# A change to a kernel

A Trainium2 kernel in Tile. Each change is traced through the code before it is run; then its result is given, and at the end why.

## The inputs

From the reference program:

~~~python
D_MODEL = 1024
BATCH = 1
SEQ = 1024
DEPTH = 2
GRID_W = 64
CTX_LEN = 256
HD = 64
D_A = D_MODEL // 2
D_B = D_MODEL - D_A
H_A = D_A // (2 * HD)
H_B = D_B // HD
QBLK = 128
WIN_R = 8
WIN_C = 16
ROPE_THETA = 10000.0
D_RNN = D_MODEL
N_RG_BLOCKS = 8
RG_BW = D_RNN // N_RG_BLOCKS
RG_C = 8.0
CONV_RNN = 4
D_FF = ((8 * D_MODEL // 3 + 127) // 128) * 128
CONV_FFN = 3
N_EVEN = (DEPTH + 1) // 2
N_ODD = DEPTH // 2
DEEPNORM_ALPHA = (2 * DEPTH) ** 0.25
DEEPNORM_BETA = (8 * DEPTH) ** -0.25
NORM_EPS = 1e-5
kernel_name = 'hybrid_diffattn_natten_rglru_dit'
_drawn_inputs = setup_inputs
def setup_inputs(seed: int = 0) -> dict:
    key = jax.random.key(seed)
    keys = list(jax.random.split(key, 40))
    f32 = jnp.float32
    def nrm(shape, scale):
        return jax.random.normal(keys.pop(), shape, f32) * scale
    u = jax.random.uniform(keys.pop(), (N_ODD, 2, D_RNN), f32, 0.81, 0.998)
    s = u ** (1.0 / RG_C)
    beta = DEEPNORM_BETA
    return {
        'x': nrm((BATCH, SEQ, D_MODEL), 1.0),
        'c': nrm((BATCH, D_MODEL), 1.0),
        'ctx': nrm((BATCH, CTX_LEN, D_MODEL), 1.0),
        'c_ctx': nrm((D_MODEL,), 1.0),
        'ada_w': nrm((DEPTH, D_MODEL, 6 * D_MODEL), 0.5 * D_MODEL ** -0.5),
        'ada_b': nrm((DEPTH, 6 * D_MODEL), 0.01),
        'ln1_g': 1.0 + nrm((DEPTH, D_MODEL), 0.02),
        'ln1_b': nrm((DEPTH, D_MODEL), 0.02),
        'ln2_g': 1.0 + nrm((DEPTH, D_MODEL), 0.02),
        'ln2_b': nrm((DEPTH, D_MODEL), 0.02),
        'ffn_w_up': nrm((DEPTH, D_MODEL, 2 * D_FF), D_MODEL ** -0.5),
        'ffn_conv_w': nrm((DEPTH, CONV_FFN, 2 * D_FF), CONV_FFN ** -0.5),
        'ffn_conv_b': nrm((DEPTH, 2 * D_FF), 0.01),
        'ffn_w_down': nrm((DEPTH, D_FF, D_MODEL), beta * D_FF ** -0.5),
        'att_w_in': nrm((N_EVEN, D_MODEL, 3 * (D_A + D_B)), D_MODEL ** -0.5),
        'att_w_out': nrm((N_EVEN, D_A + D_B, D_MODEL), beta * (D_A + D_B) ** -0.5),
        'diff_lq1': nrm((N_EVEN, HD), 0.1),
        'diff_lk1': nrm((N_EVEN, HD), 0.1),
        'diff_lq2': nrm((N_EVEN, HD), 0.1),
        'diff_lk2': nrm((N_EVEN, HD), 0.1),
        'diff_subln_g': 1.0 + nrm((N_EVEN, 2 * HD), 0.02),
        'na_rpb': nrm((N_EVEN, H_B, 2 * WIN_R - 1, 2 * WIN_C - 1), 0.02),
        'rnn_w_in': nrm((N_ODD, D_MODEL, 2 * D_RNN), D_MODEL ** -0.5),
        'rnn_conv_w': nrm((N_ODD, CONV_RNN, D_RNN), CONV_RNN ** -0.5),
        'rnn_conv_b': nrm((N_ODD, D_RNN), 0.01),
        'rg_a_param': jnp.log(s) - jnp.log1p(-s),
        'rg_wa': nrm((N_ODD, 2, N_RG_BLOCKS, RG_BW, RG_BW), RG_BW ** -0.5),
        'rg_ba': nrm((N_ODD, 2, N_RG_BLOCKS, RG_BW), 0.01),
        'rg_wx': nrm((N_ODD, 2, N_RG_BLOCKS, RG_BW, RG_BW), RG_BW ** -0.5),
        'rg_bx': nrm((N_ODD, 2, N_RG_BLOCKS, RG_BW), 0.01),
        'rnn_w_out': nrm((N_ODD, D_RNN, D_MODEL), beta * D_RNN ** -0.5),
    }
def setup_inputs(seed=0):
    import zlib
    import numpy as np
    out = dict(_drawn_inputs(seed))
    spreads = {}
    factors = {'ctx': 3.754,
     'ada_b': 5.01,
     'ffn_conv_b': 34.593,
     'diff_lq1': 8.0,
     'diff_lk1': 8.0,
     'diff_lq2': 8.0,
     'diff_lk2': 8.0,
     'diff_subln_g': 52.436,
     'na_rpb': 64.0,
     'rnn_conv_b': 8.0,
     'rg_ba': 64.0,
     'rg_bx': 64.0}
    for name, (base, spread) in spreads.items():
        noise = np.random.default_rng([zlib.crc32(name.encode()), seed]).standard_normal(out[name].shape)
        drawn = base * np.exp(spread * noise) if base else spread * noise
        out[name] = jnp.asarray(drawn.astype(out[name].dtype))
    for name, factor in factors.items():
        out[name] = (out[name] * factor).astype(out[name].dtype)
    return out
~~~

## The kernel

This version passes the check below. Parts that the changes do not touch are left out, as marked.

~~~python
from contextlib import ExitStack
import numpy as np
import concourse.bass as bass
import concourse.tile as tile
from concourse import mybir
F32 = mybir.dt.float32
F32R = mybir.dt.float32r
AF = mybir.ActivationFunctionType
ALU = mybir.AluOpType
AX = mybir.AxisListType
PSUM = bass.MemoryType.PSUM
DRAM = bass.MemoryType.DRAM
P = 128
D = 1024
KD = D // P
TL = 1024
TC = 256
T = TL + TC
NT = T // P
NTL = TL // P
GW = 64
DFF = 2816
KF = DFF // P
ALPHA = float(np.float32((2 * 2) ** 0.25))
EPS = 1e-5
LAM0 = 0.8 - 0.6
NEG = -1e30
CHUNKS = ((0, 512), (512, 512), (1024, 256))
LCHUNKS = CHUNKS[:2]
# ... lines 30 to 33 left out
C_RC = C_FC + 352
C_RG = C_RC + 40
# ... lines 36 to 52 stand in the diff
        return es.enter_context(self.tc.tile_pool(name=name, bufs=bufs, space=space, reuse_waits="tile"))
    def ld(self, out, in_):
        return self.nc.sync.dma_start(out=out, in_=in_)
# ... lines 56 to 69 stand in the diff
        mm(out, a[0], b[1], start=False, stop=False)
        mm(out, a[1], b[0], start=False, stop=last)
    def bcast_row(self, tile_, row):
        self.ld(tile_, row.to_broadcast([P, row.shape[-1]]))
    def setup(self):
        nc, c, a = self.nc, self.const, self.a
        self.ident = c.tile([P, P], F32, name="ident")
        self.ld(self.ident, a["ident"])
        self.cv = c.tile([P, C_END], F32, name="cv")
        self.ld(self.cv, a["cv"])
        self.sel = c.tile([5, 2 + 2 * P], F32, name="sel")
# ... lines 81 to 83 left out
        self.modc = [c.tile([P, 6, KD, 2], F32, name=f"modc{l}") for l in range(2)]
# ... lines 85 to 88 left out
        self.s4 = c.tile([P, KD, 4], F32R, name="s4")
# ... lines 90 to 93 left out
    def lnv(self, l, which):
        return self.cv[:, C_LN + (l * 4 + which) * 8:C_LN + (l * 4 + which) * 8 + 8]
    def fold(self, i, l_ln, ln, l_mod, sh, sc):
        nc = self.nc
        g = self.lnv(l_ln, ln).unsqueeze(2).to_broadcast([P, KD, 2])
        b = self.lnv(l_ln, ln + 1).unsqueeze(2).to_broadcast([P, KD, 2])
        m = self.modc[l_mod]
# ... lines 101 to 237 stand in the diff
            lp = pool.tile([P, 2, 64], F32, name="lp")
            nc.vector.tensor_mul(lp, lq[:, 0:2], lq[:, 2:4])
            ls = pool.tile([P, 2], F32, name="ls")
            nc.vector.tensor_reduce(ls, lp, axis=AX.X, op=ALU.add)
# ... lines 242 to 246 left out
            self.bcast_row(gv, a["subln"])
            nc.vector.tensor_scalar_mul(gv, gv, 1.0 - LAM0)
# ... lines 249 to 263 stand in the diff
                    else:
# ... lines 265 to 271 stand in the diff
                rr = pool.tile([P, 2], F32, name="rr", tag="rr", bufs=4)
                nc.vector.reciprocal(rr, ss)
                cf = pool.tile([P, 1], F32, name="cf", tag="cf", bufs=4)
                nc.vector.scalar_tensor_tensor(cf, ss[:, 0:1], rr[:, 1:2], nlam,
                                               op0=ALU.mult, op1=ALU.mult)
                p0, p1 = pr
                nc.vector.scalar_tensor_tensor(p0[:, :n], p1[:, :n], cf, p0[:, :n],
                                               op0=ALU.mult, op1=ALU.add)
                return p0, rr
            def back(h, b, p0, rr):
                v = heads[h][1]
                nk, kb0 = (NT, 0) if b < NTL else (2, NTL)
                wT = pool.tile([P, NT, P], F32, name="wT", tag="wT", bufs=2)
                for g0 in range(0, nk, 4):
                    gn = min(4, nk - g0)
                    pt = ps_t.tile([P, 4, P], F32, name="pt", tag="pt")
# ... lines 288 to 291 left out
                po = ps_t.tile([P, 4, P], F32, name="pt", tag="pt")[:, 0]
# ... lines 293 to 310 left out
    def turn_out(self, pool, psum, o, blk):
        nc = self.nc
        st = pool.tile([P, NT, P], F32, name="st", tag="st", bufs=1)
        for g0 in range(0, NT, 4):
            gn = min(4, NT - g0)
            ot = psum.tile([P, 4, P], F32, name="pt", tag="pt")
            for i in range(gn):
                nc.tensor.transpose(ot[:, i], o[:, g0 + i], self.ident)
            nc.scalar.copy(st[:, g0:g0 + gn], ot[:, :gn])
        self.ld(self.att_s[blk], st.rearrange("p t c -> p (t c)"))
    def pipeline(self, items, front, back, lag):
        got = {}
        for i in range(len(items) + lag):
            if i < len(items):
# ... lines 325 to 355 stand in the diff
            def front(pr, j, m):
                if j == 0 and m == 0:
                    load(pr)
                parts, _, bt, bi = heads[pr]
                kr0, nr = window(j)
                c0 = 768 - nr * GW
                ps = ps_s.tile([P, 1024], F32, name="ps", tag="ps")
                if nr:
                    n1 = 512 - c0
# ... lines 365 to 367 left out
                if nr:
                    b_ = bi[m] if nr == 9 else bt[m][:, kr0 - 2 * j + 7:kr0 - 2 * j + 7 + nr]
# ... lines 370 to 377 left out
            def back(pr, j, m, p, ss):
# ... lines 379 to 381 left out
                    outs["po"] = ps_o.tile([P, P], F32, name="po", tag="po")
# ... lines 383 to 392 left out
                for grp in ([blks] if blks else []) + [ctxb]:
                    pt = ps_t.tile([P, 4, P], F32, name="pt", tag="pt")
# ... lines 395 to 402 left out
                hs = slice(m * 64, m * 64 + 64)
# ... lines 404 to 407 left out
                if m == 1 and j == NT - 1:
                    self.turn_out(pool, ps_t, o, 4 + pr)
            self.pipeline([(pr, j, m) for pr in range(4) for j in range(NT) for m in range(2)],
                          front, back, LAG_N)
    def gates(self, pool, psum, l, which, n):
        nc = self.nc
        rows = pool.tile([5, D], F32, name="g_rows")
        self.ld(rows, self.gate_s[l, which])
        out = []
# ... lines 417 to 423 stand in the diff
            out.append(g)
        return out
    def ln_vecs(self, pool, l, which):
        out = []
        for i in range(2):
            t_ = pool.tile([P, D], F32, name=f"lnv{i}")
# ... lines 430 to 436 stand in the diff
            nc.vector.bn_stats(st[:, i], y[:, i * 512:i * 512 + 512])
        mv = pool.tile([P, nc.vector.BN_AGGR_DIM], F32, name="mv", tag="mv", bufs=2)
        nc.vector.bn_aggr(mv, st)
        rs = pool.tile([P, 1], F32, name="rs", tag="rs", bufs=2)
        nc.gpsimd.tensor_scalar_add(rs, mv[:, 1:2], EPS)
        nc.gpsimd.tensor_tensor(rs, rs, self.mhalf, op=ALU.pow)
        nc.vector.tensor_scalar(y, y, mv[:, 0:1], rs, op0=ALU.subtract, op1=ALU.mult)
        if x_out is not None:
            xn = pool.tile([P, D], F32, name="xn", tag="xn", bufs=2)
# ... lines 446 to 452 stand in the diff
            for g in range(2):
                pt = psum.tile([P, 4, P], F32, name="pt", tag="pt")
                for i in range(4):
                    k = g * 4 + i
                    nc.tensor.transpose(pt[:, i], y[:, k * P:(k + 1) * P], self.ident)
                for i in range(4):
                    k = g * 4 + i
                    if i % 2:
                        nc.scalar.activation(m[:, k], pt[:, i], AF.Identity, scale=A[:, k, s:s + 1],
                                             bias=B[:, k, s:s + 1])
# ... lines 463 to 510 stand in the diff
                    for t0, t1 in spans:
                        nc.vector.scalar_tensor_tensor(c[:, t0 + 1:t1], u[:, t0:t1 - 1], cvw[:, 0:1],
                                                       c[:, t0 + 1:t1], op0=ALU.mult, op1=ALU.add)
                        nc.vector.scalar_tensor_tensor(c[:, t0:t1 - 1], u[:, t0 + 1:t1], cvw[:, 2:3],
                                                       c[:, t0:t1 - 1], op0=ALU.mult, op1=ALU.add)
                    cs.append(c)
                g = pool.tile([P, n], F32, name="g", tag="g", bufs=2)
# ... lines 518 to 572 stand in the diff
            nc.vector.tensor_scalar_mul(z, ap, -1.0)
# ... lines 574 to 585 left out
            nc.vector.scalar_tensor_tensor(z, ac, 2.0, z, op0=ALU.mult, op1=ALU.add)
            nc.vector.tensor_scalar_mul(pcf, z, 8.0)
# ... lines 588 to 597 stand in the diff
                for t0, t1 in ((0, TL), (TL, T)):
                    for tap, sh in ((0, -2), (1, -1), (3, 1)):
                        lo, hi = max(t0, t0 - sh), min(t1, t1 - sh)
                        nc.vector.scalar_tensor_tensor(x[:, lo:hi], px[:, lo + sh:hi + sh],
                                                       rc[:, tap:tap + 1], x[:, lo:hi],
# ... lines 603 to 611 stand in the diff
                        pg = ps_g.tile([P, T], F32, name="pg", tag="pg")
                        for c0, cn in CHUNKS:
                            self.mm3(pg[:, c0:c0 + cn], (gh[:, 2 * d + ty], gl[:, 2 * d + ty]),
                                     (xh[:, c0:c0 + cn], xl[:, c0:c0 + cn]))
                        s_ = big(f"{tag}{d}", 1)
                        col = C_RG + bc + d * 8 + n
                        nc.scalar.activation(s_, pg, AF.Sigmoid, bias=self.cv[:, col:col + 1])
                        lst.append(s_)
                aa, tm, rr = [], [], []
                for d in range(2):
                    i = d * 8 + n
                    t_ = big("tm", 2)
# ... lines 624 to 630 left out
                for d in range(2):
# ... lines 632 to 635 left out
                    if d == 0:
                        scan(r[:, TL:T], sa[d][:, TL:T], sx[d][:, TL:T], 0.0,
                             op0=ALU.mult, op1=ALU.add)
                        scan(r[:, :TL], sa[d][:, :TL], sx[d][:, :TL], r[:, T - 1:T],
                             op0=ALU.mult, op1=ALU.add)
                    else:
                        rev = lambda ap_, t0, t1: ap_[:, t0:t1][:, ::-1]
                        scan(rev(r, TL, T), rev(sa[d], TL, T), rev(sx[d], TL, T), 0.0,
                             op0=ALU.mult, op1=ALU.add)
                        scan(rev(r, 0, TL), rev(sa[d], 0, TL), rev(sx[d], 0, TL), r[:, TL:TL + 1],
                             op0=ALU.mult, op1=ALU.add)
# ... lines 647 to 669 stand in the diff
def _chan(v):
    v = v.reshape(-1, v.shape[-1] // P, P)
    return v.reshape(-1, P).T
def _layout(inp):
# ... lines 674 to 678 left out
    o["xT"] = np.ascontiguousarray(x.T.reshape(KD, P, T).transpose(1, 0, 2))
    cc = np.stack([f["c"][0], f["c_ctx"]], -1)
    o["cc"] = np.ascontiguousarray(cc.reshape(KD, P, 2).transpose(1, 0, 2))
    aw = f["ada_w"].reshape(2, KD, P, 12, 512)
    o["ada_w"] = np.ascontiguousarray(aw.transpose(0, 3, 1, 2, 4))
    o["ada_b"] = np.ascontiguousarray(f["ada_b"].reshape(2, 12, 512))
    w = f["att_w_in"][0]
    qk = np.concatenate([w[:, 0:1024], w[:, 1536:2560]], 1)
# ... lines 687 to 697 stand in the diff
    ln = np.stack([np.stack([f["ln1_g"][l], f["ln1_b"][l], f["ln2_g"][l], f["ln2_b"][l]])
                   for l in range(2)])
    o["lnv"] = np.ascontiguousarray(ln.reshape(8, D))
    fc = np.concatenate([f["ffn_conv_w"], f["ffn_conv_b"][:, None]], 1)
    fc = fc.reshape(2, 4, 44, P).transpose(0, 2, 1, 3).reshape(2 * 44 * 4, P).T
    rc = np.concatenate([f["rnn_conv_w"][0], f["rnn_conv_b"]], 0)
    rc = rc.reshape(5, KD, P).transpose(1, 0, 2).reshape(40, P).T
    rgp = np.concatenate([_chan(f["rg_a_param"][0]), f["rg_ba"][0].reshape(16, P).T,
# ... lines 706 to 715 left out
    c0 = np.clip(np.arange(GW) - 8, 0, GW - 16)[:, None]
    cm = np.where((ck >= c0) & (ck < c0 + 16), 0.0, NEG).astype(np.float32)
    o["colmask"] = np.ascontiguousarray(np.concatenate([cm, cm], 0))
    o["ident"] = np.eye(P, dtype=np.float32)
    sel = np.zeros((5, 2 + 2 * P), np.float32)
# ... lines 721 to 725 left out
    t_ = np.arange(TL)
# ... lines 727 to 731 left out
    o["cos"] = np.ascontiguousarray(np.tile(np.cos(ang), (2, 1)))
    o["sin"] = np.ascontiguousarray(np.tile(np.sin(ang) * sign, (2, 1)))
# ... lines 734 to 748 left out
~~~

## The check

Each version is built for the chip and then run in the instruction-level simulator with its race detector on. The run must end, and the outputs must be finite and agree with the reference within bounds. A version can fail by a data race, a semaphore race, a deadlock, NaN or inf, wrong values, a read of memory that it has not written, or a refusal by the build. The simulator fills memory that was never written with NaN and refuses most reads of bytes that still belong to an earlier tile. Tile gives a tile its slot at its first write; tiles of one tag take their slots in the order in which the code first writes them, while other ready work may be reordered; a deadlock over slots is found when the kernel is built.

## Change 1, to the kernel above

~~~diff
--- before.py
+++ after.py
@@ -36,17 +36,15 @@
 C_END = C_RG + 48
 class Kernel:
     def __init__(self, nc, tc, es, a):
-        self.nc, self.tc, self.a = nc, tc, a
-        self.const = es.enter_context(tc.tile_pool(name="const", bufs=1))
-        self.dram = es.enter_context(tc.tile_pool(name="dram", bufs=1, space=DRAM))
-        d = self.dram
+        self.nc, self.tc, self.a, self.es = nc, tc, a, es
+        self.const = self.pool(es, "const", 1)
+        self.ring = self.pool(es, "ring", 3)
+        d = es.enter_context(tc.tile_pool(name="dram", bufs=1, space=DRAM))
         self.qk_s = [d.tile([P, T], F32, name=f"qk_s{i}", tag=f"qk_s{i}") for i in range(16)]
         self.v_s = d.tile([NT, P, D], F32, name="v_s", tag="v_s")
         self.att_s = d.tile([KD, P, T], F32, name="att_s", tag="att_s")
         self.g_s = d.tile([KF, P, T], F32, name="g_s", tag="g_s")
-        self.h_s = [d.tile([NT, P, KD, P], F32, name=f"h_s{i}", tag=f"h_s{i}") for i in range(3)]
         self.x_s = [d.tile([NT, P, D], F32, name=f"x_s{i}", tag=f"x_s{i}") for i in range(3)]
-        self.y_s = d.tile([NT, P, 512], F32, name="y_s", tag="y_s")
         self.r_s = d.tile([KD, P, TL], F32, name="r_s", tag="r_s")
         self.gate_s = d.tile([2, 2, 5, D], F32, name="gate_s", tag="gate_s")
     def pool(self, es, name, bufs, space=bass.MemoryType.SB):
@@ -56,14 +54,15 @@
     def split(self, raw, h, l, sub=None):
         self.nc.scalar.copy(h, raw)
         (sub or self.nc.vector).tensor_sub(l, raw, h.bitcast(F32))
-    def load_split(self, pool, src, shape, tag, rbufs, bufs, sub=None, rtag=None):
-        rtag = rtag or tag + "r"
-        raw = pool.tile(shape, F32, name=rtag, tag=rtag, bufs=rbufs)
+    def load_split(self, pool, src, shape, tag, rbufs, bufs, sub=None):
+        raw = pool.tile(shape, F32, name=tag + "r", tag=tag + "r", bufs=rbufs)
         h = pool.tile(shape, F32R, name=tag + "h", tag=tag + "h", bufs=bufs)
         l = pool.tile(shape, F32R, name=tag + "l", tag=tag + "l", bufs=bufs)
         self.ld(raw, src)
         self.split(raw, h, l, sub)
         return h, l
+    def weight(self, src, shape=(P, KD, P)):
+        return self.load_split(self.ring, src, list(shape), "w", 3, 3, self.nc.gpsimd)
     def mm3(self, out, a, b, first=True, last=True):
         mm = self.nc.tensor.matmul
         mm(out, a[0], b[0], start=first, stop=False)
@@ -101,137 +100,137 @@
         nc.vector.tensor_mul(self.modA[i], m[:, sc], g)
         nc.vector.tensor_mul(self.modB[i], m[:, sc], b)
         nc.vector.tensor_add(self.modB[i], self.modB[i], m[:, sh])
-    def ada_chunk(self, pool, psum, l, ch):
+    def ada(self, pool, psum, l, parts, halves=None):
         nc = self.nc
-        po = psum.tile([P, 512], F32, name="ada_po", tag="ada")
+        jobs = [(p, h) for h in range(2) for p in parts] if halves else [(p, None) for p in parts]
+        for part, hf in jobs:
+            hs = (0, 1) if hf is None else (hf,)
+            n = len(hs)
+            po = [psum.tile([P, 512], F32, name="ada_po", tag="ada") for _ in hs]
+            for k in range(KD):
+                src = self.a["ada_w"][l, 2 * part + hs[0]:2 * part + hs[0] + n, k]
+                w = self.weight(src.rearrange("c p n -> p c n"), (P, n, 512))
+                for i in range(n):
+                    for j in range(2):
+                        nc.tensor.matmul(po[i][0:4], self.s4[:, k], w[j][:, i],
+                                         start=k == 0 and j == 0, stop=k == KD - 1 and j == 1)
+            for i, half in enumerate(hs):
+                rows = pool.tile([5, 512], F32, name="ada_rows", tag="ada_rows", bufs=2)
+                self.ld(rows[4:5], self.a["ada_b"][l, 2 * part + half:2 * part + half + 1])
+                nc.scalar.copy(rows[0:4], po[i][0:4])
+                if part in (2, 5):
+                    self.ld(self.gate_s[l, part // 3, :, half * 512:half * 512 + 512], rows)
+                    continue
+                pc = psum.tile([P, 512], F32, name="ada_po", tag="ada")
+                for j in range(4):
+                    nc.tensor.matmul(pc[:, 2 * j:2 * j + 2], rows[:, j * P:(j + 1) * P],
+                                     self.sel[:, 0:2], start=True, stop=True)
+                dst = self.modc[l][:, part, half * 4:half * 4 + 4].rearrange("p a b -> p (a b)")
+                if part in (1, 4):
+                    nc.vector.tensor_scalar_add(dst, pc[:, 0:8], 1.0)
+                else:
+                    nc.vector.tensor_copy(dst, pc[:, 0:8])
+    def alloc_h(self, es):
+        pool = self.pool(es, "h", 1)
+        self.hh = pool.tile([P, KD, T], F32R, name="hh")
+        self.hl = pool.tile([P, KD, T], F32R, name="hl")
+    def block(self, out, w, c0, cn):
         for k in range(KD):
-            wh, wl = self.load_split(pool, self.a["ada_w"][l, ch, k], [P, 512], "adaw", 4, 2)
-            nc.tensor.matmul(po[0:4], self.s4[:, k], wh, start=k == 0, stop=False)
-            nc.tensor.matmul(po[0:4], self.s4[:, k], wl, start=False, stop=k == KD - 1)
-        rows = pool.tile([5, 512], F32, name="ada_rows", tag="ada_rows", bufs=2)
-        self.ld(rows[4:5], self.a["ada_b"][l, ch:ch + 1])
-        nc.scalar.copy(rows[0:4], po[0:4])
-        part, half = ch // 2, ch % 2
-        if part in (2, 5):
-            self.ld(self.gate_s[l, part // 3, :, half * 512:half * 512 + 512], rows)
-            return
-        pc = psum.tile([P, 512], F32, name="ada_pc", tag="ada")
-        for j in range(4):
-            nc.tensor.matmul(pc[:, 2 * j:2 * j + 2], rows[:, j * P:(j + 1) * P],
-                             self.sel[:, 0:2], start=True, stop=True)
-        dst = self.modc[l][:, part, half * 4:half * 4 + 4].rearrange("p a b -> p (a b)")
-        if part in (1, 4):
-            nc.vector.tensor_scalar_add(dst, pc[:, 0:8], 1.0)
-        else:
-            nc.vector.tensor_copy(dst, pc[:, 0:8])
-    def alloc_h(self, pool):
-        hh = pool.tile([P, KD, T], F32R, name="hh")
-        hl = pool.tile([P, KD, T], F32R, name="hl")
-        return hh, hl
-    def load_h(self, pool, hh, hl, src, n=NT):
-        for t in range(n):
-            raw = pool.tile([P, KD, P], F32, name="h_raw", tag="h_raw", bufs=3)
-            self.ld(raw, src[t])
-            sl = slice(t * P, (t + 1) * P)
-            self.split(raw, hh[:, :, sl], hl[:, :, sl])
-    def block(self, out, wh, wl, hh, hl, chunks):
-        for c0, cn in chunks:
-            for k in range(KD):
-                self.mm3(out[:, c0:c0 + cn], (wh[:, k], wl[:, k]),
-                         (hh[:, k, c0:c0 + cn], hl[:, k, c0:c0 + cn]),
-                         first=k == 0, last=k == KD - 1)
+            self.mm3(out, (w[0][:, k], w[1][:, k]),
+                     (self.hh[:, k, c0:c0 + cn], self.hl[:, k, c0:c0 + cn]), k == 0, k == KD - 1)
     def qkv(self):
         nc, a = self.nc, self.a
         with ExitStack() as es:
             pool = self.pool(es, "qkv", 1)
-            mmp = self.pool(es, "qkv_ps", 3, PSUM)
-            adp = self.pool(es, "ada_ps", 2, PSUM)
-            for ch in range(4):
-                self.ada_chunk(pool, adp, 0, ch)
-            hh, hl = self.alloc_h(pool)
-            m = self.modc[0]
-            for k in range(KD):
-                xr = pool.tile([P, T], F32, name="x_raw", tag="x_raw", bufs=2)
-                self.ld(xr, a["xT"][:, k])
-                for s, (t0, t1) in enumerate(((0, TL), (TL, T))):
-                    nc.vector.tensor_scalar(xr[:, t0:t1], xr[:, t0:t1], m[:, 1, k, s:s + 1],
-                                            m[:, 0, k, s:s + 1], op0=ALU.mult, op1=ALU.add)
-                self.split(xr, hh[:, k], hl[:, k])
-            cos = pool.tile([P, TL], F32, name="cos")
-            sin = pool.tile([P, TL], F32, name="sin")
-            self.ld(cos, a["cos"])
-            self.ld(sin, a["sin"])
-            rest = [(0, ch) for ch in range(4, 12)] + [(1, ch) for ch in range(12)]
-            def some_ada(n):
-                for _ in range(n):
-                    if rest:
-                        self.ada_chunk(pool, adp, *rest.pop(0))
-            shuf = [(i + 16) % 32 for i in range(32)]
-            for i in (0, 4, 8, 12, 1, 5, 9, 13, 2, 6, 10, 14, 3, 7, 11, 15):
-                wh, wl = self.load_split(pool, a["w_qk"][i], [P, KD, P], "w", 2, 2, nc.gpsimd)
-                q = pool.tile([P, T], F32, name="q", tag="q", bufs=2)
-                scale = 0.125 if i // 4 in (0, 2) else 1.0
-                for c0, cn in CHUNKS:
-                    ps = mmp.tile([P, 512], F32, name="mm", tag="mm", bufs=5)
+            mmp = self.pool(es, "qkv_ps", 4, PSUM)
+            adp = self.pool(es, "ada_ps", 1, PSUM)
+            hh, hl, m = self.hh, self.hl, self.modc[0]
+            self.ada(pool, adp, 0, (0, 1), True)
+            with ExitStack() as es1:
+                vp = self.pool(es1, "vproj", 1)
+                for k in range(KD):
+                    for s, (t0, t1) in enumerate(((0, TL), (TL, T))):
+                        xr = self.ring.tile([P, t1 - t0], F32, name="x_raw", tag="wr")
+                        self.ld(xr, a["xT"][:, k, t0:t1])
+                        nc.vector.tensor_scalar(xr, xr, m[:, 1, k, s:s + 1], m[:, 0, k, s:s + 1],
+                                                op0=ALU.mult, op1=ALU.add)
+                        self.split(xr, hh[:, k, t0:t1], hl[:, k, t0:t1])
+                for half in range(2):
+                    wv = []
                     for k in range(KD):
-                        self.mm3(ps[:, :cn], (wh[:, k], wl[:, k]),
-                                 (hh[:, k, c0:c0 + cn], hl[:, k, c0:c0 + cn]), k == 0, k == KD - 1)
-                    nc.scalar.mul(q[:, c0:c0 + cn], ps[:, :cn], scale)
-                if i < 8:
-                    rot = pool.tile([P, TL], F32, name="rot", tag="rot")
-                    nc.vector.stream_shuffle(rot, q[:, :TL], shuf)
-                    nc.vector.tensor_mul(rot, rot, sin)
-                    nc.gpsimd.tensor_mul(q[:, :TL], q[:, :TL], cos)
-                    nc.vector.tensor_add(q[:, :TL], q[:, :TL], rot)
-                self.ld(self.qk_s[i], q)
-                some_ada(1)
-            for half in range(2):
-                wv = [self.load_split(pool, a["w_v"][half, k], [P, 512], f"wv{k}", 4, 1, nc.gpsimd, "wvr")
-                      for k in range(KD)]
-                for t in range(NT):
-                    ps = mmp.tile([P, 512], F32, name="mm", tag="mm", bufs=5)
-                    for k in range(KD):
+                        raw = self.ring.tile([P, 512], F32, name="wvr", tag="wr")
+                        h = vp.tile([P, 512], F32R, name="wvh", tag=f"wvh{k}")
+                        lo = vp.tile([P, 512], F32R, name="wvl", tag=f"wvl{k}")
+                        self.ld(raw, a["w_v"][half, k])
+                        self.split(raw, h, lo, nc.gpsimd)
+                        wv.append((h, lo))
+                    for t in range(NT):
+                        ps = mmp.tile([P, 512], F32, name="mm", tag="mm")
                         sl = slice(t * P, (t + 1) * P)
-                        self.mm3(ps, (hh[:, k, sl], hl[:, k, sl]), wv[k], k == 0, k == KD - 1)
-                    v = pool.tile([P, 512], F32, name="v", tag="v", bufs=2)
-                    nc.scalar.copy(v, ps)
-                    self.ld(self.v_s[t, :, half * 512:half * 512 + 512], v)
-                some_ada(2)
-            some_ada(len(rest))
+                        for k in range(KD):
+                            self.mm3(ps, (hh[:, k, sl], hl[:, k, sl]), wv[k], k == 0, k == KD - 1)
+                        v = vp.tile([P, 512], F32, name="v", tag="v", bufs=2)
+                        nc.scalar.copy(v, ps)
+                        self.ld(self.v_s[t, :, half * 512:half * 512 + 512], v)
+            with ExitStack() as es1:
+                qp = self.pool(es1, "qkproj", 1)
+                cos = qp.tile([P, TL], F32, name="cos")
+                sin = qp.tile([P, TL], F32, name="sin")
+                self.ld(cos, a["cos"])
+                self.ld(sin, a["sin"])
+                shuf = [(i + 16) % 32 for i in range(32)]
+                for n, i in enumerate((0, 4, 1, 5, 2, 6, 3, 7, 8, 12, 9, 13, 10, 14, 11, 15)):
+                    w = self.weight(a["w_qk"][i])
+                    q = qp.tile([P, T], F32, name="q", tag="q", bufs=2)
+                    scale = 0.125 if i // 4 in (0, 2) else 1.0
+                    for c0, cn in CHUNKS:
+                        ps = mmp.tile([P, 512], F32, name="mm", tag="mm")
+                        self.block(ps[:, :cn], w, c0, cn)
+                        nc.scalar.mul(q[:, c0:c0 + cn], ps[:, :cn], scale)
+                    if i < 8:
+                        rot = qp.tile([P, TL], F32, name="rot", tag="rot")
+                        nc.vector.stream_shuffle(rot, q[:, :TL], shuf)
+                        nc.vector.tensor_mul(rot, rot, sin)
+                        nc.gpsimd.tensor_mul(q[:, :TL], q[:, :TL], cos)
+                        nc.vector.tensor_add(q[:, :TL], q[:, :TL], rot)
+                    self.ld(self.qk_s[i], q)
+                    if n in (3, 6, 9):
+                        self.ada(pool, adp, 0, (1 + n // 3,), True)
             self.fold(0, 0, 0, 0, 3, 4)
-            self.fold(1, 0, 2, 1, 0, 1)
-            self.fold(2, 1, 0, 1, 3, 4)
-    def qk_parts(self, pool, iq, ik, m):
+    def heads(self, n):
         nc = self.nc
-        rows = slice(m * 64, m * 64 + 64)
-        qr = pool.tile([P, T], F32, name="qr", tag="qr", bufs=2)
-        kr = pool.tile([P, T], F32, name="kr", tag="kr", bufs=2)
-        for t_, i in ((qr, iq), (kr, ik)):
-            self.ld(t_[0:64], self.qk_s[i][rows])
-            self.ld(t_[64:128], self.qk_s[i][rows])
-        qs = pool.tile([P, T], F32R, name="qs", tag=f"qs{m}", bufs=2)
-        kh = pool.tile([P, T], F32R, name="kh", tag=f"kh{m}", bufs=2)
-        kl = pool.tile([P, T], F32R, name="kl", tag=f"kl{m}", bufs=2)
-        nc.vector.tensor_copy(qs, qr)
-        nc.gpsimd.tensor_sub(qs[64:128], qr[64:128], qs[64:128].bitcast(F32))
-        nc.vector.tensor_copy(kh, kr)
-        nc.gpsimd.tensor_sub(kl, kr, kh.bitcast(F32))
-        return qs, kh, kl
-    def load_v(self, pool, hb):
-        v = pool.tile([P, NT, P], F32, name="v", tag="v", bufs=2)
-        self.ld(v, self.v_s[:, :, hb * P:(hb + 1) * P].rearrange("t p e -> p t e"))
-        return v
+        pool = self.sets[n % 2]
+        iq, ik = (n, 4 + n) if n < 4 else (4 + n, 8 + n)
+        parts = []
+        for m in range(2):
+            rows = slice(m * 64, m * 64 + 64)
+            qr = pool.tile([P, T], F32, name="qr", tag="qr")
+            kr = pool.tile([P, T], F32, name="kr", tag="kr")
+            for t_, i in ((qr, iq), (kr, ik)):
+                self.ld(t_[0:64], self.qk_s[i][rows])
+                self.ld(t_[64:128], self.qk_s[i][rows])
+            qs = pool.tile([P, T], F32R, name="qs", tag=f"qs{m}")
+            kh = pool.tile([P, T], F32R, name="kh", tag=f"kh{m}")
+            kl = pool.tile([P, T], F32R, name="kl", tag=f"kl{m}")
+            nc.vector.tensor_copy(qs, qr)
+            nc.gpsimd.tensor_sub(qs[64:128], qr[64:128], qs[64:128].bitcast(F32))
+            nc.vector.tensor_copy(kh, kr)
+            nc.gpsimd.tensor_sub(kl, kr, kh.bitcast(F32))
+            parts.append((qs, kh, kl))
+        v = pool.tile([P, NT, P], F32, name="v", tag="v")
+        self.ld(v, self.v_s[:, :, n * P:(n + 1) * P].rearrange("t p e -> p t e"))
+        return parts, v
     def scores(self, out, parts, tq, k0, n):
         qs, kh, kl = parts
         mm = self.nc.tensor.matmul
         q = qs[:, tq:tq + P]
         mm(out, q, kh[:, k0:k0 + n], start=True, stop=False)
         mm(out, q, kl[:, k0:k0 + n], start=False, stop=True)
-    def diff_attention(self):
+    def diff_attention(self, ps_s0):
         nc, a = self.nc, self.a
         with ExitStack() as es:
             pool = self.pool(es, "datt", 1)
-            ps_s = self.pool(es, "d_s", 1, PSUM)
+            ps_s = (ps_s0, self.pool(es, "d_s1", 1, PSUM))
             ps_t = self.pool(es, "d_t", 2, PSUM)
             lq = pool.tile([P, 4, 64], F32, name="lq")
             self.ld(lq, a["lqk"].unsqueeze(0).to_broadcast([P, 4, 64]))
@@ -249,15 +248,14 @@
             heads, outs = {}, {}
             def front(h, b):
                 if b == 0:
-                    heads[h] = ([self.qk_parts(pool, h, 4 + h, m) for m in range(2)],
-                                self.load_v(pool, h))
+                    heads[h] = self.heads(h)
                 parts = heads[h][0]
                 n = T if b < NTL else TC
                 nm = pool.tile([P, 2], F32, name="nm", tag="nm", bufs=4)
                 ss = pool.tile([P, 2], F32, name="ss", tag="ss", bufs=4)
                 pr = []
                 for m in range(2):
-                    ps = ps_s.tile([P, T], F32, name="ps", tag=f"ps{m}")
+                    ps = ps_s[m].tile([P, T], F32, name="ps", tag="ps")
                     if b < NTL:
                         for c0, cn in CHUNKS:
                             self.scores(ps[:, c0:c0 + cn], parts[m], b * P, c0, cn)
@@ -265,7 +263,7 @@
                         self.scores(ps[:, :TC], parts[m], b * P, TL, TC)
                     nc.vector.tensor_reduce(nm[:, m:m + 1], ps[:, :n], axis=AX.X, op=ALU.max,
                                             negate=True)
-                    p = pool.tile([P, T], F32, name="p", tag=f"p{m}", bufs=3)
+                    p = pool.tile([P, T], F32, name="p", tag=f"p{m}", bufs=2)
                     nc.scalar.activation(p[:, :n], ps[:, :n], AF.Exp, bias=nm[:, m:m + 1],
                                          accum_out=ss[:, m:m + 1])
                     pr.append(p)
@@ -325,31 +323,31 @@
                 got[i] = front(*items[i])
             if i >= lag:
                 back(*items[i - lag], *got.pop(i - lag))
-    def nat_attention(self):
+    def nat_attention(self, bpool):
         nc, a = self.nc, self.a
         with ExitStack() as es:
             pool = self.pool(es, "natt", 1)
             ps_s = self.pool(es, "n_s", 2, PSUM)
             ps_t = self.pool(es, "n_t", 3, PSUM)
             ps_o = self.pool(es, "n_o", 1, PSUM)
-            cm = pool.tile([P, GW], F32, name="cm")
+            cm = bpool.tile([P, GW], F32, name="cm")
             self.ld(cm, a["colmask"])
             heads = {}
             outs = {}
             def load(pr):
-                parts = [self.qk_parts(pool, 8 + pr, 12 + pr, m) for m in range(2)]
+                parts, v = self.heads(4 + pr)
                 bt, bi = [], []
                 for m in range(2):
-                    b_ = pool.tile([P, 15, GW], F32, name="bt", tag=f"bt{m}", bufs=2)
+                    b_ = bpool.tile([P, 15, GW], F32, name="bt", tag=f"bt{m}", bufs=2)
                     self.ld(b_, a["rpb"][2 * pr + m])
                     nc.gpsimd.tensor_add(b_, b_, cm.unsqueeze(1).to_broadcast([P, 15, GW]))
-                    i_ = pool.tile([P, 9, GW], F32, name="bi", tag=f"bi{m}", bufs=2)
+                    i_ = bpool.tile([P, 9, GW], F32, name="bi", tag=f"bi{m}", bufs=2)
                     nc.vector.tensor_copy(i_, b_[:, 3:12])
                     nc.gpsimd.tensor_scalar_add(i_[0:64, 8], i_[0:64, 8], NEG)
                     nc.gpsimd.tensor_scalar_add(i_[64:128, 0], i_[64:128, 0], NEG)
                     bt.append(b_)
                     bi.append(i_)
-                heads[pr] = parts, self.load_v(pool, 4 + pr), bt, bi
+                heads[pr] = parts, v, bt, bi
             def window(j):
                 kr0 = min(max(2 * j - 4, 0), 8)
                 return kr0, (9 if 2 <= j <= 5 else 8) if j < NTL else 0
@@ -417,7 +415,7 @@
         for s in range(n):
             g = pool.tile([P, D], F32, name=f"g{s}")
             for half in range(2):
-                ps = psum.tile([P, 512], F32, name="g_ps", tag="o")
+                ps = psum.tile([P, 512], F32, name="g_ps", tag="pt")
                 nc.tensor.matmul(ps, self.sel[:, 2 + s * P:2 + (s + 1) * P],
                                  rows[:, half * 512:half * 512 + 512], start=True, stop=True)
                 nc.scalar.copy(g[:, half * 512:half * 512 + 512], ps)
@@ -430,7 +428,7 @@
             self.bcast_row(t_, self.a["lnv"][l * 4 + which * 2 + i:l * 4 + which * 2 + i + 1])
             out.append(t_)
         return out
-    def ln_tile(self, pool, psum, y, t, gb, x_out, fold, h_out):
+    def ln_tile(self, pool, psum, y, t, gb, x_out, fold):
         nc = self.nc
         st = pool.tile([P, 2, nc.vector.BN_STATS_DIM], F32, name="st", tag="st", bufs=2)
         for i in range(2):
@@ -446,7 +444,7 @@
             nc.gpsimd.tensor_mul(xn, y, gb[0])
             nc.gpsimd.tensor_add(xn, xn, gb[1])
             self.ld(x_out, xn)
-        if h_out is not None:
+        if fold is not None:
             s = 0 if t < NTL else 1
             A, B = self.modA[fold], self.modB[fold]
             m = pool.tile([P, KD, P], F32, name="m", tag="m", bufs=2)
@@ -463,48 +461,66 @@
                     else:
                         nc.vector.tensor_scalar(m[:, k], pt[:, i], A[:, k, s:s + 1],
                                                 B[:, k, s:s + 1], op0=ALU.mult, op1=ALU.add)
-            self.ld(h_out, m)
-    def mix_out(self, src, w, nt, l, x_in, x_out, fold, h_out):
+            sl = slice(t * P, (t + 1) * P)
+            self.split(m, self.hh[:, :, sl], self.hl[:, :, sl])
+    def proj_ln(self, src, w, nk, l, which, nt, x_in, x_out, nx, fold, sizes):
         nc = self.nc
         with ExitStack() as es:
-            pool = self.pool(es, "mo", 1)
-            ps_o = self.pool(es, "mo_o", 4, PSUM)
-            ps_t = self.pool(es, "mo_t", 4, PSUM)
-            wo = [self.load_split(pool, w[:, k], [P, D], f"wo{k}", 2, 1, nc.gpsimd, "wor") for k in range(KD)]
-            gt = self.gates(pool, ps_o, l, 0, 1 + (nt > NTL))
-            gb = self.ln_vecs(pool, l, 0)
-            for t in range(nt):
-                ah, al = self.load_split(pool, src[:, :, t * P:(t + 1) * P].rearrange("k p t -> p k t"),
-                                         [P, KD, P], "at", 2, 2)
-                x = pool.tile([P, D], F32, name="x", tag="x", bufs=2)
-                self.ld(x, x_in[t])
-                y = pool.tile([P, D], F32, name="y", tag="y", bufs=2)
-                for half in range(2):
+            pool = self.pool(es, "pj", 1)
+            ps_o = self.pool(es, "pj_o", 7, PSUM)
+            ps_t = self.pool(es, "pj_t", 1, PSUM)
+            units = [(t, half) for t in range(nt) for half in range(2)]
+            gt = gb = None
+            ys = {}
+            for size in sizes:
+                group, units = units[:size], units[size:]
+                t0, t1 = group[0][0], group[-1][0] + 1
+                n = (t1 - t0) * P
+                acc = [ps_o.tile([P, 512], F32, name="o", tag="o") for _ in group]
+                for k in range(nk):
+                    wh, wl = self.weight(w[k], (P, D))
+                    ar = pool.tile([P, 512], F32, name="ar", tag="ar", bufs=3)
+                    ah = pool.tile([P, 512], F32R, name="ah", tag="ah", bufs=3)
+                    al = pool.tile([P, 512], F32R, name="al", tag="al", bufs=3)
+                    self.ld(ar[:, :n], src[k, :, t0 * P:t1 * P])
+                    self.split(ar[:, :n], ah[:, :n], al[:, :n])
+                    for (t, half), o in zip(group, acc):
+                        ts = slice((t - t0) * P, (t - t0 + 1) * P)
+                        hs = slice(half * 512, half * 512 + 512)
+                        self.mm3(o, (ah[:, ts], al[:, ts]), (wh[:, hs], wl[:, hs]),
+                                 k == 0, k == nk - 1)
+                if gt is None:
+                    gt = self.gates(pool, ps_t, l, which, 1 + (nt > NTL))
+                    gb = self.ln_vecs(pool, l, which)
+                for (t, half), o in zip(group, acc):
                     hs = slice(half * 512, half * 512 + 512)
-                    ps = ps_o.tile([P, 512], F32, name="o", tag="o")
-                    for k in range(KD):
-                        self.mm3(ps, (ah[:, k], al[:, k]), (wo[k][0][:, hs], wo[k][1][:, hs]),
-                                 k == 0, k == KD - 1)
-                    nc.vector.tensor_mul(y[:, hs], ps, gt[t >= NTL][:, hs])
-                nc.vector.scalar_tensor_tensor(y, x, ALPHA, y, op0=ALU.mult, op1=ALU.add)
-                self.ln_tile(pool, ps_t, y, t, gb, x_out[t], fold, h_out[t])
-    def ffn_up(self, l, src, nt):
+                    if half == 0:
+                        ys[t] = pool.tile([P, D], F32, name="y", tag="y", bufs=3)
+                    y = ys[t]
+                    nc.vector.tensor_mul(y[:, hs], o, gt[t >= NTL][:, hs])
+                    if half == 1:
+                        x = pool.tile([P, D], F32, name="x", tag="x", bufs=2)
+                        self.ld(x, x_in[t])
+                        nc.vector.scalar_tensor_tensor(y, x, ALPHA, y, op0=ALU.mult, op1=ALU.add)
+                        self.ln_tile(pool, ps_t, ys.pop(t), t, gb, x_out[t] if t < nx else None, fold)
+    def ffn_up(self, l, nt, ada=()):
         nc, a = self.nc, self.a
         n = nt * P
         chunks = CHUNKS if n > TL else LCHUNKS
         spans = ((0, TL), (TL, T)) if n > TL else ((0, TL),)
+        ada = list(ada)
         with ExitStack() as es:
             pool = self.pool(es, "up", 1)
             psum = self.pool(es, "up_ps", 2, PSUM)
-            hh, hl = self.alloc_h(pool)
-            self.load_h(pool, hh, hl, src, nt)
+            adp = self.pool(es, "up_ada", 2, PSUM) if ada else None
             for j in range(KF):
                 cs = []
                 for part in range(2):
                     jb = part * KF + j
-                    wh, wl = self.load_split(pool, a["w_up"][l, jb], [P, KD, P], "w", 3, 2, nc.gpsimd)
+                    w = self.weight(a["w_up"][l, jb])
                     u = psum.tile([P, n], F32, name="u", tag="u")
-                    self.block(u, wh, wl, hh, hl, chunks)
+                    for c0, cn in chunks:
+                        self.block(u[:, c0:c0 + cn], w, c0, cn)
                     cvw = self.cv[:, C_FC + (l * 44 + jb) * 4:C_FC + (l * 44 + jb) * 4 + 4]
                     c = pool.tile([P, n], F32, name="c", tag=f"c{part}", bufs=2)
                     nc.scalar.activation(c, u, AF.Identity, scale=cvw[:, 1:2], bias=cvw[:, 3:4])
@@ -518,55 +534,16 @@
                 nc.scalar.activation(g, cs[0], AF.Gelu_apprx_tanh)
                 nc.vector.tensor_mul(g, g, cs[1])
                 self.ld(self.g_s[j, :, :n], g)
-    def ffn_down(self, l, nt, x_in, x_out, nx, fold, h_out):
-        nc, a = self.nc, self.a
-        KH = KF // 2
-        with ExitStack() as es:
-            pool = self.pool(es, "dn", 1)
-            ps_o = self.pool(es, "dn_o", 4, PSUM)
-            ps_t = self.pool(es, "dn_t", 4, PSUM)
-            gt = self.gates(pool, ps_o, l, 1, 1 + (nt > NTL))
-            gb = self.ln_vecs(pool, l, 1)
-            for half in range(2):
-                hs = slice(half * 512, half * 512 + 512)
-                wd = []
-                for k in range(KF):
-                    raw = pool.tile([P, 512], F32, name="wdr", tag="wdr", bufs=4)
-                    h = pool.tile([P, 512], F32R, name="wdh", tag=f"wdh{k}")
-                    lo = pool.tile([P, 512], F32R, name="wdl", tag=f"wdl{k}")
-                    self.ld(raw, a["w_dn"][l, half, k])
-                    self.split(raw, h, lo, nc.gpsimd)
-                    wd.append((h, lo))
-                for t in range(nt):
-                    ps = ps_o.tile([P, 512], F32, name="o", tag="o")
-                    for q in range(2):
-                        gh, gl = self.load_split(
-                            pool, self.g_s[q * KH:(q + 1) * KH, :, t * P:(t + 1) * P].rearrange(
-                                "k p t -> p k t"), [P, KH, P], "gt", 2, 2)
-                        for k in range(KH):
-                            kk = q * KH + k
-                            self.mm3(ps, (gh[:, k], gl[:, k]), wd[kk], kk == 0, kk == KF - 1)
-                    x = pool.tile([P, 512], F32, name="x", tag="x", bufs=2)
-                    self.ld(x, x_in[t, :, hs])
-                    y = pool.tile([P, D], F32, name="y", tag="y", bufs=2)
-                    nc.vector.tensor_mul(y[:, hs], ps, gt[t >= NTL][:, hs])
-                    nc.vector.scalar_tensor_tensor(y[:, hs], x, ALPHA, y[:, hs],
-                                                   op0=ALU.mult, op1=ALU.add)
-                    if half == 0:
-                        self.ld(self.y_s[t], y[:, hs])
-                    else:
-                        self.ld(y[:, 0:512], self.y_s[t])
-                        self.ln_tile(pool, ps_t, y, t, gb, x_out[t] if t < nx else None, fold,
-                                     h_out[t] if h_out is not None else None)
-    def rnn(self, src):
+                if ada and j % 2 == 1:
+                    l_, p_ = ada.pop(0)
+                    self.ada(pool, adp, l_, (p_,))
+    def rnn(self):
         nc, a = self.nc, self.a
         with ExitStack() as es:
             pool = self.pool(es, "rnn", 1)
             ps_x = self.pool(es, "r_x", 1, PSUM)
             ps_y = self.pool(es, "r_y", 1, PSUM)
             ps_g = self.pool(es, "r_g", 1, PSUM)
-            hh, hl = self.alloc_h(pool)
-            self.load_h(pool, hh, hl, src)
             ap = self.cv[:, C_RG:C_RG + 16]
             t16 = lambda n: pool.tile([P, 16], F32, name=n)
             z, e, s, q, ac, cf, pcf = (t16(n) for n in ("z", "e", "s", "q", "ac", "cf", "pcf"))
@@ -588,10 +565,11 @@
             nc.vector.tensor_scalar_mul(cf, z, -8.0)
             big = lambda tag, bufs=1, w=T, dt=F32: pool.tile([P, w], dt, name=tag, tag=tag, bufs=bufs)
             for n in range(KD):
-                wh, wl = self.load_split(pool, a["w_ri"][8 + n], [P, KD, P], "w", 2, 2, nc.gpsimd)
+                w = self.weight(a["w_ri"][8 + n])
                 gh, gl = self.load_split(pool, a["w_rg"][n], [P, 4, P], "wg", 1, 2, nc.gpsimd)
                 px = ps_x.tile([P, T], F32, name="px", tag="px")
-                self.block(px, wh, wl, hh, hl, CHUNKS)
+                for c0, cn in CHUNKS:
+                    self.block(px[:, c0:c0 + cn], w, c0, cn)
                 rc = self.cv[:, C_RC + n * 5:C_RC + n * 5 + 5]
                 x = big("x", 2)
                 nc.scalar.activation(x, px, AF.Identity, scale=rc[:, 2:3], bias=rc[:, 4:5])
@@ -603,9 +581,10 @@
                                                        op0=ALU.mult, op1=ALU.add)
                 xh, xl = big("xh", 1, T, F32R), big("xl", 1, T, F32R)
                 self.split(x, xh, xl)
-                wh, wl = self.load_split(pool, a["w_ri"][n], [P, KD, P], "w", 2, 2, nc.gpsimd)
+                w = self.weight(a["w_ri"][n])
                 py = ps_y.tile([P, TL], F32, name="py", tag="py")
-                self.block(py, wh, wl, hh, hl, LCHUNKS)
+                for c0, cn in LCHUNKS:
+                    self.block(py[:, c0:c0 + cn], w, c0, cn)
                 sa, sx = [], []
                 for d in range(2):
                     for ty, lst, tag, bc in ((0, sa, "sa", 16), (1, sx, "sx", 32)):
@@ -647,23 +626,35 @@
                     rr.append(r)
                 yg = big("yg", 1, TL)
                 nc.scalar.activation(yg, py, AF.Gelu_apprx_tanh)
-                ro = big("ro", 1, TL)
-                nc.gpsimd.tensor_add(ro, rr[0][:, :TL], rr[1][:, :TL])
+                ro = rr[0][:, :TL]
+                nc.gpsimd.tensor_add(ro, ro, rr[1][:, :TL])
                 nc.vector.tensor_mul(ro, ro, yg)
                 self.ld(self.r_s[n], ro)
     def run(self):
         a = self.a
         self.setup()
-        self.qkv()
-        self.diff_attention()
-        self.nat_attention()
-        self.mix_out(self.att_s, a["w_ao"], NT, 0, a["x"], self.x_s[0], 0, self.h_s[0])
-        self.ffn_up(0, self.h_s[0], NT)
-        self.ffn_down(0, NT, self.x_s[0], self.x_s[1], NTL, 1, self.h_s[1])
-        self.rnn(self.h_s[1])
-        self.mix_out(self.r_s, a["w_ro"], NTL, 1, self.x_s[1], self.x_s[2], 2, self.h_s[2])
-        self.ffn_up(1, self.h_s[2], NTL)
-        self.ffn_down(1, NTL, self.x_s[2], a["out"], NTL, None, None)
+        with ExitStack() as es:
+            set0 = self.pool(es, "set0", 1)
+            esp = ExitStack()
+            ps0 = self.pool(esp, "d_s0", 1, PSUM)
+            with ExitStack() as es1:
+                self.alloc_h(es1)
+                self.qkv()
+            bpool = self.pool(es, "bias", 1)
+            self.sets = (set0, self.pool(es, "set1", 1))
+            self.diff_attention(ps0)
+            esp.close()
+            self.nat_attention(bpool)
+        self.alloc_h(self.es)
+        self.proj_ln(self.att_s, a["w_ao"], KD, 0, 0, NT, a["x"], self.x_s[0], NT, 0, (7, 7, 6))
+        self.ffn_up(0, NT, [(0, 5)] + [(1, p) for p in range(6)])
+        self.fold(1, 0, 2, 1, 0, 1)
+        self.fold(2, 1, 0, 1, 3, 4)
+        self.proj_ln(self.g_s, a["w_dn"][0], KF, 0, 1, NT, self.x_s[0], self.x_s[1], NTL, 1, (7, 7, 6))
+        self.rnn()
+        self.proj_ln(self.r_s, a["w_ro"], KD, 1, 0, NTL, self.x_s[1], self.x_s[2], NTL, 2, (6, 6, 4))
+        self.ffn_up(1, NTL)
+        self.proj_ln(self.g_s, a["w_dn"][1], KF, 1, 1, NTL, self.x_s[2], a["out"], NTL, None, (6, 6, 4))
 def _blocks(w, n):
     k, c = w.shape
     return np.ascontiguousarray(w.reshape(k // P, P, c // n, n).transpose(2, 1, 0, 3))
@@ -687,11 +678,10 @@
     o["w_qk"] = _blocks(qk, P)
     wv = np.stack([w[:, 1024:1536], w[:, 2560:3072]], 0)
     o["w_v"] = np.ascontiguousarray(wv.reshape(2, KD, P, 512))
-    o["w_ao"] = np.ascontiguousarray(f["att_w_out"][0].reshape(KD, P, D).transpose(1, 0, 2))
-    o["w_ro"] = np.ascontiguousarray(f["rnn_w_out"][0].reshape(KD, P, D).transpose(1, 0, 2))
+    o["w_ao"] = np.ascontiguousarray(f["att_w_out"][0].reshape(KD, P, D))
+    o["w_ro"] = np.ascontiguousarray(f["rnn_w_out"][0].reshape(KD, P, D))
     o["w_up"] = np.stack([_blocks(f["ffn_w_up"][l], P) for l in range(2)])
-    o["w_dn"] = np.ascontiguousarray(
-        f["ffn_w_down"].reshape(2, KF, P, 2, 512).transpose(0, 3, 1, 2, 4))
+    o["w_dn"] = np.ascontiguousarray(f["ffn_w_down"].reshape(2, KF, P, D))
     o["w_ri"] = _blocks(f["rnn_w_in"][0], P)
     rg = np.stack([f["rg_wa"][0], f["rg_wx"][0]], 1)
     o["w_rg"] = np.ascontiguousarray(rg.reshape(4, KD, P, P).transpose(1, 2, 0, 3))
~~~

### Trace

**Step 1. The diff, hunk by hunk.**
- `__init__`: adds SBUF pool `ring` (3 bufs). DRAM tiles `h_s` and `y_s` go.
- `load_split` loses `rtag`. `weight` uses tags `wr`, `wh`, `wl` in the ring.
- `ada`: tiles `po` and `pc` share tag `ada`. `alloc_h` makes `hh`, `hl` members. `block` takes one chunk.
- `qkv`: sub-pools `vproj` and `qkproj`; PSUM `mm` 4 and `ada` 1.
- `heads`: single-buffered tags in `sets[n % 2]`.
- `diff_attention`: `ps` in two PSUM pools, `p` bufs 3 to 2.
- `nat_attention`: `cm`, `bt`, `bi` move to `bpool`.
- `gates` uses tag `pt`. `ln_tile` splits `m` straight into `hh`/`hl`.
- `proj_ln` replaces `mix_out` and `ffn_down`; groups of up to 7 banks.
- `ffn_up` gains `ada`; `rnn` uses the ring and drops `ro`.
- `run`: new pool nesting. `_layout`: `w_ao`, `w_ro` become (KD, P, D), `w_dn` (2, KF, P, D).

**Step 2. PSUM banks.** A bank holds 2 KiB per partition, and there are 8.
- qkv: `d_s0` [P,1280] F32 = 5120 B = 3 banks; 3 + 4 + 1 = 8.
- diff: 3 + 3 + 2 = 8.
- nat, after `esp.close()`: 2×2 + 3 + 1 = 8.
- `proj_ln`: 7 + 1 = 8. `ffn_up` layer 0: 2×3 + 2 = 8.
- `rnn`: 3 + 2 + 3 = 8.

Each of these phases fits exactly.

**Step 3. SBUF in the v projection, in bytes.** Ring 3 tags × 3 × 4096 = 36864. `set0`: `qr`, `kr`, three tags for each `m`, and `v` are 9 × 5120 = 46080. `hh` + `hl` = 81920. `ada_rows` 4096. `vproj`: 16 × 2048 + 2 × 2048 = 36864. The sum is 205824. With about 208 KiB = 212992 usable, 7168 remain for `const`. Its visible tiles: ident 512, `cv` about 504 columns = 2016, `sel` 1032, `modc` 768, `modA`/`modB` about 384, `s4` 128, near 4900 in all. Some setup lines are left out, so roughly 2 KiB of slack stands against small unseen tiles.

**Step 4. SBUF elsewhere.** Diff: 36864 + 2×46080 + bias (256 + 15360 + 9216 = 24832) = 153856, plus const near 5200. That leaves about 53900. Visible `datt`: `p` 20480, `wT` 10240, `st` 5120, `lq`/`lp` 1536; `o` is unseen, and two copies of it would add 10240, giving about 47600. It fits. The `natt` remainder is left out and its total cannot be formed. `proj_ln`: const + ring + h about 124000; `ar`/`ah`/`al` 18432, `y` 12288, `x`, `xn`, `m` 8192 each, rows 4096, `g` and `lnv` 8192 each: 75776, total about 199800. `rnn` trades `h_raw` 12 KiB and `w` 24 KiB for the 36 KiB ring and loses `ro`, so it shrinks.

**Step 5. Can `ada` deadlock on its slots?** In qkv, `halves` is True, so `hs` has one entry. `po` takes the only slot, and `nc.scalar.copy(rows[0:4], po[i][0:4])` is its last read. Then `pc` takes the slot. In `ffn_up` two `po` fill both slots; at i=0 the copy frees the first for `pc`, and at i=1 there is again a freed one. The weight is [P,n,512], `w[j][:, i]` is [P,512], and the two accumulations lie in separate banks. No cycle.

**Step 6. Are all ada parts written before use?** Parts 0 and 1 of layer 0 precede the x modulation. At n = 3, 6, 9, `1 + n // 3` gives 2, 3, 4. `fold(0, 0, 0, 0, 3, 4)` follows. Gate part 2 is ready for the first `proj_ln`. `ffn_up(0)` has 7 entries and 11 odd values of j, so (0,5) and all of layer 1 finish. Folds 1 and 2 come after that, and `gates(l=0, which=1)` later still. All closed.

**Step 7. Ring order.** In order, `wr` holds ada weights, 16 pieces of x, 16 `wvr`, then q/k weights. For half 1, `wvh0` has one slot and waits for half 0's matmuls for all ten t; up to three raws may wait in the ring. Does half 0 need any later ring tile? Its operands `wv` and `hh` are already written, so it drains. Both `x_raw` and `wvr` fit in 4096 B.

**Step 8. Heads.** n=0 gives (0,4), n=3 (3,7), n=4 (8,12), n=7 (11,15), matching the old indices; v columns `n * P` match too. Head 2 overwrites `set0` after head 0's last readers, which stand before it in code unless the lag exceeds a head. Inside a head, `qr` for m=1 waits for m=0's `tensor_copy` and `tensor_sub`, both already issued. `kh` and `kl` carry m in their tags, so both parts live together.

**Step 9. `p` with two buffers.** The lag is left out. For lag 1, items i and i-1 are live: two. For lag 2, the exp of item 2 would need item 0's slot. Is that a cycle? `back` of item 0 reads item 0's `p0` and takes `wT`, `pt` and output slots, none of which `front` of item 2 writes. It is ready work and can go ahead of that exp. No cycle appears on the printed lines.

**Step 10. `proj_ln` by hand.** nt=10 gives 20 units. Group 1: (0,0)..(3,0), t0=0, t1=4, n=512. Group 2: (3,1)..(6,1), t0=3, t1=7, n=512. Group 3: (7,0)..(9,1), n=384. `ys[3]` is made in group 1 and popped in group 2; `y` has three slots, while y0 to y2 end in group 1. For nt=8, sizes 6, 6, 4 give n = 384, 384, 256. Each accumulator has its own bank, so interleaved start flags clear no neighbour; the Trainium skill's page on PSUM puts that clearing at bank × quadrant. Group 2's start waits for `tensor_mul(y[:, hs], o, ...)`, whose `gt` comes from `ps_t`, not `ps_o`. No cycle. Layouts `w[k]` [P,D] and `src[k, :, ...]` match the new arrays.

**Step 11. `hh` rewritten in place.** `proj_ln` on `g_s` writes `hh`, which `ffn_up`'s matmuls read. They are the same tile, so Tile's WAR tracking holds the copies back. Fold 1 writes all ten tiles before `rnn` reads them; fold 2 writes eight, and `ffn_up(1, NTL)` reads only `LCHUNKS`. Each column is written before it is read.

**Step 12. Pool lifetimes.** `esp` closes `ps0` while the SBUF pools `bias` and `set1` stay open; among PSUM pools the order is last in, first out. `h` closes before `bias` and `set1` take its space. `alloc_h(self.es)` runs after both sets close. How the builder treats an order mixed across spaces is not shown.

**Step 13. `rnn` tail.** `ro` is a view of `rr[0]`; the add reads both operands at the same indices it writes, and no later line reads `rr[0]` in its old form. GpSimd touches SBUF only here.

**Step 14. Weighing.** No certain fault stands. What remains is space in the v projection (about 2 KiB slack), unseen `natt` tiles, and pool closing order. The riskiest new access is the straddling `ys[3]` with seven live banks, closed by `ys.pop(t)` in group 2 and by the per-bank accumulators. The forecast is a pass; failing that, a build refusal for space.

Verdict before the run: it passes the check (chance of passing: 74 in 100).

### Result

The version passed the check.

## Why change 1 passed

A near version deadlocked:

~~~text
DeadlockException: Deadlock detected!
Tile ada_rows_1982 (needed by I-1983, InstDMACopy from kernel.py::53) is waiting for a slot of tag 'ada_rows' (without tag= or offset=, a tile's tag is its name) of pool 'qkv' (bufs=2); all of that tag's slots are held by ada_rows_1619, ada_rows_1623.
Tile v_4069 (needed by I-4070, InstDMACopy from kernel.py::53) is waiting for a slot of tag 'v' (without tag= or offset=, a tile's tag is its name) of pool 'set0' (bufs=1); all of that tag's slots are held by v_2941.
Tile ada_po_1538 (needed by I-1547, InstMatmult from kernel.py::115) is waiting for a slot of tag 'ada' of pool 'ada_ps' (bufs=1); all of that tag's slots are held by ada_po_1537.
[cut]
~~~

From that version to this one:

~~~diff
--- before.py
+++ after.py
@@ -196,5 +196,5 @@
                     self.ld(self.qk_s[i], q)
                     if n in (3, 6, 9):
-                        self.ada(pool, adp, 0, (1 + n // 3,))
+                        self.ada(pool, adp, 0, (1 + n // 3,), True)
             self.fold(0, 0, 0, 0, 3, 4)
     def heads(self, n):
~~~

The easiest place to break was `ada` inside `qkv`, where `adp` has `bufs=1`. There the call `self.ada(pool, adp, 0, (1 + n // 3,), True)` makes `hs` one entry. So one `po` takes the slot, eight k steps fill it, `nc.scalar.copy(rows[0:4], po[i][0:4])` reads it last, and `pc` or the next `po` follows.

The near version left out `True`, the only line that differs. `hs` became `(0, 1)` and two accumulators were open at once over one slot. Its message says `ada_po_1538`, needed by a matmul of `ada`, waits while `ada_po_1537` holds the only slot. `ada_po_1537` is freed only after its copy, hence after its k = 7 matmul. The `i = 1` matmuls of k = 0, 1 and 2 hold all three `wh`/`wl` slots of `weight`, so k = 3 gets no weight. That weight link is derived from the code; the printed part of the message shows no wait on a weight slot. The waits on `ada_rows` and `v` are likely consequences.

The rule is from the code and the message: tiles alive together must not exceed the slots of their tag. In `ffn_up` the two-half form stands, protected by `adp = self.pool(es, "up_ada", 2, PSUM)`.

On a chip. No chip run of this version is shown, and a pass in the simulator leaves that open.

The trace in hindsight. Step 5 decided it: "`halves` is True, so `hs` has one entry", set against the single slot, and the two slots in `ffn_up`. 

The recounts hold: 205824 B in the v projection, 8 banks in each phase of step 2, groups of 512, 512 and 384 columns, and 7 entries against 11 odd j. The pass settles the open doubts for the build: space in the v projection and `natt`, and the pool closing order of step 12. Steps 3 and 4 rested partly on left-out tiles and step 9 on the left-out lag.

To carry over. When a helper opens several accumulators at once and is called with PSUM pools of different depth, count at every call how many tiles of that tag live before the first is read out, and compare with the slots of that tag in that pool.
